# # Start-up and output-projection scheduling: loads on the sync queue, single-step RMS statistics, reordered PE blocks and feed-forward splits

A Trainium2 kernel in raw Bass, reviewed for correctness before it was run.

## The reference

~~~python
import jax, jax.numpy as jnp
from jax import lax
import numpy as np
D_MODEL = 1024
BATCH = 1
SEQ = 512
DEPTH = 1
MIX_WIDTH = D_MODEL
N_BRANCH = 3
CONV_A_K = 3
CONF_K = 31
CHUNK = 128
SGU_HEADS = 8
SGU_HEAD_DIM = MIX_WIDTH // SGU_HEADS
D_FF = 4 * D_MODEL
EPS = 1e-6
IN_COLS = 3 * MIX_WIDTH + 2 * MIX_WIDTH + 2 * MIX_WIDTH + N_BRANCH * D_MODEL
SPLITS = tuple(int(s) for s in np.cumsum([MIX_WIDTH] * 7 + [D_MODEL] * 2))
kernel_name = "hybrid_conv_sgu_gated_block"
def rms_norm(x, g):
    xf = x.astype(jnp.float32)
    y = xf * lax.rsqrt(jnp.mean(xf * xf, axis=-1, keepdims=True) + EPS)
    return (y * g.astype(jnp.float32)).astype(x.dtype)
def layer_norm(x, g, b):
    xf = x.astype(jnp.float32)
    mu = jnp.mean(xf, axis=-1, keepdims=True)
    var = jnp.mean(jnp.square(xf - mu), axis=-1, keepdims=True)
    y = (xf - mu) * lax.rsqrt(var + EPS)
    return (y * g.astype(jnp.float32) + b.astype(jnp.float32)).astype(x.dtype)
def causal_dwconv(x, w):
    k, c = w.shape
    return lax.conv_general_dilated(
        x, w[:, None, :].astype(x.dtype), window_strides=(1,), padding=[(k - 1, 0)],
        dimension_numbers=("NWC", "WIO", "NWC"), feature_group_count=c)
def spatial_gating(u, v, ln_g, ln_b, ws, bs):
    b, s, w = v.shape
    v = layer_norm(v, ln_g, ln_b).reshape(b, s // CHUNK, CHUNK, SGU_HEADS, SGU_HEAD_DIM)
    causal = jnp.tril(jnp.ones((CHUNK, CHUNK), dtype=bool))
    ws_c = jnp.where(causal[None], ws, jnp.zeros_like(ws))
    mixed = jnp.einsum("hts,bcshd->bcthd", ws_c, v) + jnp.transpose(bs)[:, :, None]
    return u * mixed.reshape(b, s, w)
def hybrid_mixer(xn, w_in, conv_a_w, conf_dw_w, conf_dw_b, conf_ln_g, conf_ln_b,
                 sgu_ln_g, sgu_ln_b, sgu_ws, sgu_b, w_branch, w_out):
    z = xn @ w_in
    a_h, a_b, a_c, c_a, c_g, s_u, s_v, g_a, g_c, g_s = jnp.split(z, SPLITS, axis=-1)
    y_a = a_b * causal_dwconv(a_c * a_h, conv_a_w)
    y_c = causal_dwconv(c_a * jax.nn.sigmoid(c_g), conf_dw_w) + conf_dw_b
    y_c = jax.nn.silu(layer_norm(y_c, conf_ln_g, conf_ln_b))
    y_s = spatial_gating(jax.nn.gelu(s_u), jax.nn.gelu(s_v), sgu_ln_g, sgu_ln_b, sgu_ws, sgu_b)
    merged = (jax.nn.sigmoid(g_a) * (y_a @ w_branch[0])
              + jax.nn.sigmoid(g_c) * (y_c @ w_branch[1])
              + jax.nn.sigmoid(g_s) * (y_s @ w_branch[2]))
    return merged @ w_out
def setup_inputs(seed: int = 0) -> dict:
    key = jax.random.key(seed)
    ks = jax.random.split(key, 24)
    n = jax.random.normal
    f32 = jnp.float32
    def gain(k, shape):
        return 1.0 + 0.05 * n(k, shape, f32)
    return {
        "x": n(ks[0], (BATCH, SEQ, D_MODEL), f32),
        "norm_mix_pre": gain(ks[1], (DEPTH, D_MODEL)),
        "norm_mix_post": gain(ks[2], (DEPTH, D_MODEL)),
        "norm_ffn_pre": gain(ks[3], (DEPTH, D_MODEL)),
        "norm_ffn_post": gain(ks[4], (DEPTH, D_MODEL)),
        "w_in": n(ks[5], (DEPTH, D_MODEL, IN_COLS), f32) * D_MODEL ** -0.5,
        "conv_a_w": n(ks[6], (DEPTH, CONV_A_K, MIX_WIDTH), f32) * CONV_A_K ** -0.5,
        "conf_dw_w": n(ks[7], (DEPTH, CONF_K, MIX_WIDTH), f32) * CONF_K ** -0.5,
        "conf_dw_b": 0.02 * n(ks[8], (DEPTH, MIX_WIDTH), f32),
        "conf_ln_g": gain(ks[9], (DEPTH, MIX_WIDTH)),
        "conf_ln_b": 0.02 * n(ks[10], (DEPTH, MIX_WIDTH), f32),
        "sgu_ln_g": gain(ks[11], (DEPTH, MIX_WIDTH)),
        "sgu_ln_b": 0.02 * n(ks[12], (DEPTH, MIX_WIDTH), f32),
        "sgu_ws": n(ks[13], (DEPTH, SGU_HEADS, CHUNK, CHUNK), f32) * CHUNK ** -0.5,
        "sgu_b": 1.0 + 0.1 * n(ks[14], (DEPTH, SGU_HEADS, CHUNK), f32),
        "w_branch": n(ks[15], (DEPTH, N_BRANCH, MIX_WIDTH, D_MODEL), f32) * MIX_WIDTH ** -0.5,
        "w_out": n(ks[16], (DEPTH, D_MODEL, D_MODEL), f32) * D_MODEL ** -0.5,
        "w_ff1": n(ks[17], (DEPTH, D_MODEL, D_FF), f32) * D_MODEL ** -0.5,
        "w_ff2": n(ks[18], (DEPTH, D_FF, D_MODEL), f32) * D_FF ** -0.5,
    }
def reference(x, norm_mix_pre, norm_mix_post, norm_ffn_pre, norm_ffn_post, w_in, conv_a_w,
              conf_dw_w, conf_dw_b, conf_ln_g, conf_ln_b, sgu_ln_g, sgu_ln_b, sgu_ws, sgu_b,
              w_branch, w_out, w_ff1, w_ff2):
    for l in range(DEPTH):
        h = rms_norm(x, norm_mix_pre[l])
        m = hybrid_mixer(h, w_in[l], conv_a_w[l], conf_dw_w[l], conf_dw_b[l], conf_ln_g[l],
                         conf_ln_b[l], sgu_ln_g[l], sgu_ln_b[l], sgu_ws[l], sgu_b[l],
                         w_branch[l], w_out[l])
        x = x + rms_norm(m, norm_mix_post[l])
        h = rms_norm(x, norm_ffn_pre[l])
        f = jnp.square(jax.nn.relu(h @ w_ff1[l])) @ w_ff2[l]
        x = x + rms_norm(f, norm_ffn_post[l])
    return x
_drawn_inputs = setup_inputs
def setup_inputs(seed=0):
    import zlib
    import numpy as np
    out = dict(_drawn_inputs(seed))
    spreads = {}
    factors = {'conf_dw_b': 4.471,
     'conf_ln_g': 2.931,
     'conf_ln_b': 8.0,
     'sgu_ln_g': 4.687,
     'sgu_ln_b': 8.0}
    for name, (base, spread) in spreads.items():
        noise = np.random.default_rng([zlib.crc32(name.encode()), seed]).standard_normal(out[name].shape)
        drawn = base * np.exp(spread * noise) if base else spread * noise
        out[name] = __import__('jax').numpy.asarray(drawn.astype(out[name].dtype))
    for name, factor in factors.items():
        out[name] = (out[name] * factor).astype(out[name].dtype)
    return out
~~~

## The kernel before

This version passed the check below.

Parts that the change does not touch are left out, as marked.

~~~python
from contextlib import ExitStack
import concourse.bass as bass
from concourse import mybir
F32 = mybir.dt.float32
F32R = mybir.dt.float32r
ALU = mybir.AluOpType
ACT = mybir.ActivationFunctionType
P = 128
D = 1024
SEQ = 512
KT = D // P
CH = SEQ // P
HALF = D // 2
CONV_A = 3
CONF_K = 31
PAD = CONF_K - 1
QUARTERS = 4
EPS = 1e-6
RING = 4
RAW = 2
EARLY = 3
COL_A = 0
COL_CONF = COL_A + CONV_A
COL_CONF_B = COL_CONF + CONF_K
COL_LN_G = COL_CONF_B + 1
COL_LN_B = COL_LN_G + 1
COL_SGU_G = COL_LN_B + 1
COL_SGU_B = COL_SGU_G + 1
COLS = COL_SGU_B + 1
ROW_MIX_PRE, ROW_MIX_POST, ROW_FFN_PRE, ROW_FFN_POST = range(4)
U_V = 0
U_MIX = U_V + 2 * CH
PER_TILE = 6
U_GATE = U_MIX + PER_TILE * KT
U_OUT = U_GATE + 3 * 2 * KT
U_FF = U_OUT + KT
PER_QUARTER = 2 * KT
UNITS = U_FF + QUARTERS * PER_QUARTER
TAPS_OWN = (4, 4, 3, 4)
TAPS_NEXT = (3, 3)
N_OWN, N_NEXT = sum(TAPS_OWN), sum(TAPS_NEXT)
N_LATE = CONF_K - 1 - N_OWN - N_NEXT
BLOCKS = ((0, 0), (1, 0), (0, 1), (1, 1), (2, 0), (2, 1), (3, 0), (3, 1))
class Count:
    def __init__(self, first, i=None, per=0):
        self.first, self.i, self.per = first, i, per
    def plus(self, n):
        return Count(self.first + n, self.i, self.per)
    def times(self, n, more=0):
        here = n * self.first + more
        return here if self.i is None else self.i * (n * self.per) + here
    @property
    def ring(self):
        return self.first % RING
    @property
# ... lines 56 to 60 left out
def build(nc, x_d, units_d, cols_d, rows_d, ws_d, bs_d, out_d):
    with ExitStack() as ctx:
        def sb(name, shape, dt=F32):
            return ctx.enter_context(nc.sbuf_tensor(name, shape, dt))
        def sem(name):
            return ctx.enter_context(nc.semaphore(name))
# ... lines 67 to 110 left out
        ps = ctx.enter_context(nc.psum_tensor("ps", [P, 8, 512], F32))
# ... lines 112 to 117 left out
        spatial_loaded = [sem(f"spatial_loaded{n}") for n in range(2)]
        w_hi_ready = sem("w_hi_ready")
        w_lo_ready = sem("w_lo_ready")
        unit_done = sem("unit_done")
        consts_ready = sem("consts_ready")
        cols_scaled = sem("cols_scaled")
        sumsq_ready = sem("sumsq_ready")
        meansq_step = sem("meansq_step")
        rstd_ready = sem("rstd_ready")
        x_weighted = sem("x_weighted")
        normed = sem("normed")
        turned = sem("turned")
        act_hi_ready = sem("act_hi_ready")
        act_lo_ready = sem("act_lo_ready")
        v_ready = sem("v_ready")
        bn_ready = sem("bn_ready")
        v_rstd_ready = sem("v_rstd_ready")
        v_normed = sem("v_normed")
        pads_ready = sem("pads_ready")
# ... lines 137 to 184 left out
        out_stored = sem("out_stored")
        def block_whole(engine, c, half, before, first_unit):
            if c < CH - 1:
                engine.wait_ge(block_done, before + BLOCKS.index((c, half)) + 1)
            else:
                engine.wait_ge(unit_done, first_unit + CH * (half + 1))
        block = ctx.enter_context(nc.Block())
        @block.sync
        def _(sp):
            def load(unit, slot):
                sp.dma_start(raw[:, slot, :], units_d[unit]).then_inc(raw_loaded[slot], 16)
            for slot in range(RAW):
                load(slot, slot)
            with sp.Fori(1, UNITS // RAW) as i:
                for slot in range(RAW):
                    sp.wait_ge(w_lo_ready, i * RAW + (slot - RAW + 1))
                    load(i * RAW + slot, slot)
            for c in range(CH):
                for half in range(2):
                    sp.wait_ge(out_ready, 2 * c + half + 1)
                    w = slice(half * HALF, (half + 1) * HALF)
                    sp.dma_start(out_d[c * P:(c + 1) * P, w], by_token[:, c, w]).then_inc(out_stored, 16)
            sp.wait_ge(out_stored, 16 * 2 * CH)
        @block.gpsimd
        def _(pool):
            nc.gpsimd.memset(power[:, :], -0.5).then_inc(consts_ready, 1)
            nc.gpsimd.memset(ident[:, :], 0.0).then_inc(consts_ready, 1)
            nc.gpsimd.memset(mean_of[:, :], 1.0 / D).then_inc(consts_ready, 1)
            nc.gpsimd.memset(ones[:, :].bitcast(F32), 1.0).then_inc(consts_ready, 1)
            pool.wait_ge(consts_ready, 4)
            nc.gpsimd.affine_select(out=ident[:, :], in_=ident[:, :], compare_op=ALU.not_equal,
                                    fill=1.0, base=0, pattern=[[-1, P]],
                                    channel_multiplier=1).then_inc(consts_ready, 1)
            steps = 0
            def inverse_rms(n, column, halves=False):
                nonlocal steps
                pool.wait_ge(sumsq_ready, column + 1 + halves)
                total = sumsq[:, column:column + 1]
                if halves:
                    nc.gpsimd.tensor_tensor(meansq[:, n:n + 1], total, sumsq[:, column + 1:column + 2],
                                            ALU.add).then_inc(meansq_step, 1)
                    steps += 1
                    pool.wait_ge(meansq_step, steps)
                    total = meansq[:, n:n + 1]
                nc.gpsimd.tensor_scalar(meansq[:, n:n + 1], total, 1.0 / D, EPS,
                                        ALU.mult, ALU.add).then_inc(meansq_step, 1)
                steps += 1
                pool.wait_ge(meansq_step, steps)
                nc.gpsimd.tensor_tensor(rstd[:, n:n + 1], meansq[:, n:n + 1], power[:, 0:1],
                                        ALU.pow).then_inc(rstd_ready, 1)
            for c in range(CH):
                inverse_rms(c, c)
            def load_spatial(j, slot):
                pool.dma_start(ws_raw[:, slot, :], ws_d[j]).then_inc(spatial_loaded[slot], 16)
                pool.dma_start(bs_row[:, slot, :],
                               bs_d[j:j + 1, :].to_broadcast([P, P])).then_inc(spatial_loaded[slot], 16)
            def mask_spatial(slot, loads):
                pool.wait_ge(spatial_loaded[slot], loads)
                nc.gpsimd.affine_select(out=ws_raw[:, slot, :], in_=ws_raw[:, slot, :],
                                        compare_op=ALU.is_ge, fill=0.0, base=0, pattern=[[1, P]],
                                        channel_multiplier=-1).then_inc(ws_masked, 1)
            for j in range(2):
                load_spatial(j, j)
            pool.wait_ge(bn_ready, 3 * CH)
            nc.gpsimd.tensor_scalar(v_rstd[:, 0, :], mv[:, :, 1], 1.0, EPS, ALU.mult,
                                    ALU.add).then_inc(v_rstd_ready, 1)
            pool.wait_ge(v_rstd_ready, 1)
            nc.gpsimd.tensor_tensor(v_rstd[:, 1, :], v_rstd[:, 0, :], power[:, :],
                                    ALU.pow).then_inc(v_rstd_ready, 1)
            for j in range(KT):
                if j >= 2:
                    pool.wait_ge(s_step, 3 * (j - 1))
                    load_spatial(j, j % 2)
                mask_spatial(j % 2, 32 * (j // 2 + 1))
            for j in range(KT):
                pool.wait_ge(conf_tap, KT * (N_OWN + N_NEXT) + N_LATE * (j + 1))
                if j == 0:
                    pool.wait_ge(s_step, 3 * KT)
                    nc.gpsimd.tensor_copy(u_act[:, :], conf[:, j, :]).then_inc(chan_sum, 1)
                else:
                    pool.wait_ge(chan_sum, j)
                    nc.gpsimd.tensor_tensor(u_act[:, :], u_act[:, :], conf[:, j, :],
                                            ALU.add).then_inc(chan_sum, 1)
            for j in range(1, KT):
                pool.wait_ge(squared, j + 1)
                if j > 1:
                    pool.wait_ge(sq_sum, j - 1)
                nc.gpsimd.tensor_tensor(nrm[:, 0, :], nrm[:, 0, :], nrm[:, j, :],
                                        ALU.add).then_inc(sq_sum, 1)
            for c in range(CH):
                inverse_rms(CH + 2 * c, CH + 3 * c, halves=True)
                inverse_rms(CH + 2 * c + 1, CH + 3 * c + 2)
            pool.wait_ge(turned, 4 * CH)
            nc.gpsimd.memset(wide[:, :], 0.0).then_inc(wide_cleared, 1)
            for c in range(CH):
                inverse_rms(3 * CH + c, 4 * CH + 2 * c, halves=True)
        @block.scalar
        def _(act):
            def copy_hi(dst, src, scale=1.0):
                return nc.scalar.activation(dst, src, ACT.Copy, scale=scale)
            def split_hi(u, into=None, free=True):
                act.wait_ge(raw_loaded[u.raw], u.loads())
                if free and u.first >= RING:
                    act.wait_ge(unit_done, u.times(1, 1 - RING))
                copy_hi(w_hi[:, u.ring, :] if into is None else into,
                        raw[:, u.raw, :]).then_inc(w_hi_ready, 1)
            def after(u):
                act.wait_ge(unit_done, u.times(1, 1))
            def sum_squares(n, src, dump):
                nc.scalar.activation(dump, src, ACT.Square,
                                     accum_out=sumsq[:, n:n + 1]).then_inc(sumsq_ready, 1)
            def turned_hi(n, c, dst, banks):
                for g in range(2):
                    act.wait_ge(turned, 2 * n + g + 1)
                    copy_hi(dst[:, 4 * g:4 * g + 4, c * P:(c + 1) * P],
                            ps[:, banks + g, :].rearrange("p (k t) -> p k t", k=4)
                            ).then_inc(act_hi_ready, 1)
            for c in range(CH):
                act.dma_start(resid[:, c, :], x_d[c * P:(c + 1) * P, :]).then_inc(x_loaded[c], 16)
                if c == 0:
                    act.dma_start(row[0], rows_d[ROW_MIX_PRE:ROW_MIX_PRE + 1, :].to_broadcast([P, D])
                                  ).then_inc(rows_loaded, 16)
            act.dma_start(cols[:, :, :], cols_d).then_inc(cols_loaded, 16)
            for c in range(CH):
                act.wait_ge(x_loaded[c], 16)
                sum_squares(c, resid[:, c, :].rearrange("p (b n) -> p b n", b=2),
                            ps[:, 2 * c:2 * c + 2, :])
                if c >= 1:
                    turned_hi(c - 1, c - 1, a_hi, 2 * (c - 1))
                split_hi(Count(c))
            turned_hi(CH - 1, CH - 1, a_hi, 2 * (CH - 1))
            for n in range(2 * CH):
# ... lines 317 to 325 left out
            def mix_tile(u, j, b):
                tile = j.times(1)
                after(u)
                if j.first:
                    act.wait_ge(glu_ready, j.times(1))
                nc.scalar.activation(th, ps[:, 0, :], ACT.Tanh, scale=0.5).then_inc(th_ready, 1)
                split_hi(u.plus(RING))
                after(u.plus(1))
# ... lines 334 to 342 left out
                act.wait_ge(v_normed, CH)
                copy_hi(v_hi[:, :, :], by_token[:, :, bass.ds(j.times(P), P)]).then_inc(v_hi_ready, 1)
                act.wait_ge(ws_masked, j.times(1, 1))
                copy_hi(ws_hi[:, :], ws_raw[:, b, :]).then_inc(ws_hi_ready, 1)
# ... lines 347 to 356 left out
                nc.scalar.activation(y_a[:, :], prod[:, 0:SEQ], ACT.Copy,
                                     scale=cols[:, tile, COL_A:COL_A + 1]).then_inc(a_tap0, 1)
                after(u.plus(4))
                split_hi(u.plus(4 + RING))
# ... lines 361 to 375 left out
            def gate(u, n, b):
# ... lines 377 to 379 left out
                nc.scalar.activation(duo[:, b, :], ps[:, 2 * b, :], ACT.Tanh,
                                     scale=0.5).then_inc(gate_ready, 1)
                split_hi(u.plus(RING))
            def behind_branch(u):
# ... lines 384 to 393 left out
            for j in range(KT):
                u = Count(U_GATE + 2 * KT + 2 * j)
                gate(u, Count(KT + j), j % 2)
                if j in (2, 3):
                    for t in range(4 * (j - 2), 4 * (j - 1)):
                        act.wait_ge(centred, t + 1)
                        nc.scalar.activation(nrm[:, t, :], conf[:, t, :], ACT.Square).then_inc(squared, 1)
                if j == 5:
                    act.wait_ge(var_step, 2)
                    nc.scalar.activation(y_s[:, :], y_s[:, :], ACT.Sqrt).then_inc(conf_rstd, 1)
                behind_branch(u)
                for t in SILU_TILES.get(j, ()):
                    act.wait_ge(scaled, t + 1)
                    nc.scalar.activation(nrm[:, t, :], conf[:, t, :], ACT.Identity,
                                         bias=cols[:, t, COL_LN_B:COL_LN_B + 1],
                                         scale=cols[:, t, COL_LN_G:COL_LN_G + 1]).then_inc(affine, 1)
                    act.wait_ge(affine, t + 1)
                    nc.scalar.activation(conf[:, t, :], nrm[:, t, :], ACT.Tanh,
                                         scale=0.5).then_inc(silu_th, 1)
                for t in SILU_TILES.get(j, ()):
                    act.wait_ge(silu, t + 1)
                    copy_hi(b_hi[:, t, :], nrm[:, t, :], 0.5).then_inc(y_c_hi, 1)
            act.wait_ge(y_c_lo, KT)
            act.dma_start(resid[:, :, :], x_d.rearrange("(c p) n -> p c n", p=P)).then_inc(x_again, 16)
            for n, r in enumerate((ROW_MIX_POST, ROW_FFN_PRE, ROW_FFN_POST)):
                act.dma_start(row[n], rows_d[r:r + 1, :].to_broadcast([P, D])).then_inc(rows_again, 16)
            with act.Fori(0, KT // 2) as i:
                for b in range(2):
# ... lines 422 to 426 left out
                    copy_hi(c_hi[:, j.times(1), :], merged[:, j.times(1), :], 0.5).then_inc(merged_hi, 1)
                    split_hi(u.plus(1 + RING))
            for n in range(CH):
                split_hi(Count(U_OUT + CH + n), resident(a_hi, n), free=False)
            for c in range(CH):
                for half in range(2):
                    block_whole(act, c, half, 0, U_OUT)
                    sum_squares(CH + 3 * c + half, ps[:, 2 * c + half, :],
                                by_token[:, c, half * HALF:(half + 1) * HALF])
                act.wait_ge(mixed_in, 4 * c + 3)
                sum_squares(CH + 3 * c + 2, resid[:, c, :].rearrange("p (b n) -> p b n", b=2),
                            ps[:, 2 * c:2 * c + 2, :])
                if c == CH - 2:
                    for n in range(RING):
                        act.wait_ge(unit_done, U_OUT + n + 1)
                        split_hi(Count(U_FF + n), free=False)
                if c < CH - 1:
                    turned_hi(CH + c, c, b_hi, 2 * c)
            turned_hi(2 * CH - 1, CH - 1, b_hi, 2 * (CH - 1))
            def hidden_unit(u, n):
                after(u)
                if n.first % KT >= 2:
                    act.wait_ge(hidden_lo, n.times(1, -1))
                h = duo[:, n.first % 2, :]
                nc.scalar.activation(h, ps[:, n.first % KT, :], ACT.Relu).then_inc(hidden_relu, 1)
                act.wait_ge(hidden_relu, n.times(1, 1))
                nc.scalar.activation(a_hi[:, n.first % KT, :], h, ACT.Square).then_inc(hidden_hi, 1)
                split_hi(u.plus(RING))
            with act.Fori(0, QUARTERS - 1) as q:
# ... lines 456 to 471 left out
        def _(dve):
            def lo(dst, src, hi, scale=None):
                if scale is None:
                    return nc.vector.tensor_tensor(dst, src, hi, ALU.subtract)
                return nc.vector.scalar_tensor_tensor(out=dst, in0=src, scalar=scale, in1=hi,
                                                      op0=ALU.mult, op1=ALU.subtract)
            def split_lo(u, into=None, hi=None):
                dve.wait_ge(w_hi_ready, u.times(1, 1))
                lo(w_lo[:, u.ring, :] if into is None else into, raw[:, u.raw, :],
                   w_hi[:, u.ring, :] if hi is None else hi).then_inc(w_lo_ready, 1)
            def after(u):
                dve.wait_ge(unit_done, u.times(1, 1))
            def turned_lo(n, c, hi, dst, banks):
                for g in range(2):
                    dve.wait_ge(act_hi_ready, 2 * n + g + 1)
                    lo(dst[:, 4 * g:4 * g + 4, c * P:(c + 1) * P],
                       ps[:, banks + g, :].rearrange("p (k t) -> p k t", k=4),
                       hi[:, 4 * g:4 * g + 4, c * P:(c + 1) * P]).then_inc(act_lo_ready, 1)
            dve.wait_ge(rows_loaded, 16)
            for c in range(CH):
                dve.wait_ge(x_loaded[c], 16)
                nc.vector.tensor_tensor(by_token[:, c, :], resid[:, c, :], row[0],
                                        ALU.mult).then_inc(x_weighted, 1)
                dve.wait_ge(rstd_ready, c + 1)
                dve.wait_ge(x_weighted, c + 1)
                nc.vector.tensor_scalar(by_token[:, c, :], by_token[:, c, :], rstd[:, c:c + 1], None,
                                        ALU.mult).then_inc(normed, 1)
                if c >= 1:
                    turned_lo(c - 1, c - 1, a_hi, a_lo, 2 * (c - 1))
                split_lo(Count(c))
            turned_lo(CH - 1, CH - 1, a_hi, a_lo, 2 * (CH - 1))
            dve.wait_ge(cols_loaded, 16)
            taps = cols[:, :, COL_CONF:COL_CONF + CONF_K]
            nc.vector.tensor_scalar(taps, taps, 0.5, None, ALU.mult).then_inc(cols_scaled, 1)
            def statistics(half):
                for c in range(CH):
                    dve.wait_ge(v_ready, half * CH + c + 1)
                    nc.vector.bn_stats(bn[:, c, half, :],
                                       by_token[:, c, half * HALF:(half + 1) * HALF]).then_inc(bn_ready, 1)
            for n in range(2 * CH):
                u = Count(U_V + n)
# ... lines 513 to 521 left out
            for c in range(CH):
                nc.vector.tensor_scalar(by_token[:, c, :], by_token[:, c, :], mv[:, c, 0:1],
                                        v_rstd[:, 1, c:c + 1], ALU.subtract, ALU.mult).then_inc(v_normed, 1)
            nc.vector.memset(glu[:, :, 0:PAD], 0.0).then_inc(pads_ready, 1)
            nc.vector.memset(prod[:, 0:CONV_A - 1], 0.0).then_inc(pads_ready, 1)
            dve.wait_ge(pads_ready, 2)
            def conf_taps(tile, first, many, before):
                for n in range(many):
# ... lines 530 to 532 left out
                    nc.vector.scalar_tensor_tensor(
                        out=conf[:, tile, :], in0=glu[:, tile, k:k + SEQ],
                        scalar=cols[:, tile, COL_CONF + k:COL_CONF + k + 1], in1=conf[:, tile, :],
                        op0=ALU.mult, op1=ALU.add).then_inc(conf_tap, 1)
            def mix_tile(u, j, b, first):
                tile = j.times(1)
# ... lines 539 to 559 left out
                nc.vector.scalar_tensor_tensor(out=glu[:, tile, PAD:], in0=th, scalar=1.0,
                                               in1=ps[:, 1, :], op0=ALU.add,
                                               op1=ALU.mult).then_inc(glu_ready, 1)
                split_lo(u.plus(1 + RING))
                taps_next(1)
# ... lines 565 to 648 left out
            for j in range(KT):
# ... lines 650 to 657 left out
                if j == 5:
                    dve.wait_ge(stat_done, 2)
                    nc.vector.tensor_scalar(y_s[:, :], ps[:, 5, :], EPS, None, ALU.add).then_inc(var_step, 1)
                    dve.wait_ge(var_step, 1)
                    nc.vector.reciprocal(y_s[:, :], y_s[:, :]).then_inc(var_step, 1)
                for t in SILU_TILES.get(j, ()):
                    dve.wait_ge(conf_rstd, 1)
                    nc.vector.tensor_tensor(conf[:, t, :], conf[:, t, :], y_s[:, :],
                                            ALU.mult).then_inc(scaled, 1)
                add_branch(u, Count(KT + j), Count(j), j % 2)
                split_lo(u.plus(1 + RING))
                for t in SILU_TILES.get(j, ()):
                    dve.wait_ge(silu_th, t + 1)
                    nc.vector.scalar_tensor_tensor(out=nrm[:, t, :], in0=conf[:, t, :], scalar=1.0,
                                                   in1=nrm[:, t, :], op0=ALU.add,
                                                   op1=ALU.mult).then_inc(silu, 1)
                for t in SILU_TILES.get(j, ()):
                    dve.wait_ge(y_c_hi, t + 1)
# ... lines 676 to 688 left out
                split_lo(Count(U_OUT + CH + n), resident(a_lo, n), resident(a_hi, n))
            dve.wait_ge(x_again, 16)
            dve.wait_ge(rows_again, 48)
            for c in range(CH):
                for half in range(2):
                    w = slice(half * HALF, (half + 1) * HALF)
                    dve.wait_ge(sumsq_ready, CH + 3 * c + half + 1)
                    nc.vector.tensor_tensor(by_token[:, c, w], ps[:, 2 * c + half, :], row[0][:, w],
                                            ALU.mult).then_inc(mixed_in, 1)
                dve.wait_ge(rstd_ready, CH + 2 * c + 1)
                dve.wait_ge(mixed_in, 4 * c + 2)
                nc.vector.scalar_tensor_tensor(out=resid[:, c, :], in0=by_token[:, c, :],
                                               scalar=rstd[:, CH + 2 * c:CH + 2 * c + 1],
                                               in1=resid[:, c, :], op0=ALU.mult,
                                               op1=ALU.add).then_inc(mixed_in, 1)
                dve.wait_ge(mixed_in, 4 * c + 3)
                nc.vector.tensor_tensor(by_token[:, c, :], resid[:, c, :], row[1],
                                        ALU.mult).then_inc(mixed_in, 1)
                dve.wait_ge(rstd_ready, CH + 2 * c + 2)
                dve.wait_ge(mixed_in, 4 * c + 4)
                nc.vector.tensor_scalar(by_token[:, c, :], by_token[:, c, :],
                                        rstd[:, CH + 2 * c + 1:CH + 2 * c + 2], None,
                                        ALU.mult).then_inc(normed, 1)
                if c == CH - 2:
                    for n in range(RING):
                        split_lo(Count(U_FF + n))
                if c < CH - 1:
                    turned_lo(CH + c, c, b_hi, b_lo, 2 * c)
            turned_lo(2 * CH - 1, CH - 1, b_hi, b_lo, 2 * (CH - 1))
            def hidden_unit(u, n):
                place = n.first % KT
                h = duo[:, n.first % 2, :]
                after(u)
                split_lo(u.plus(RING))
                dve.wait_ge(hidden_hi, n.times(1, 1))
                nc.vector.tensor_tensor(h, h, h, ALU.mult).then_inc(hidden_sq, 1)
                dve.wait_ge(hidden_sq, n.times(1, 1))
                lo(a_lo[:, place, :], h, a_hi[:, place, :]).then_inc(hidden_lo, 1)
            dve.wait_ge(wide_cleared, 1)
            with dve.Fori(0, QUARTERS - 1) as q:
                for n in range(KT):
                    hidden_unit(Count(U_FF + n, q, PER_QUARTER), Count(n, q, KT))
                for n in range(KT):
                    u = Count(U_FF + KT + n, q, PER_QUARTER)
                    after(u)
                    if n % CH == CH - 1:
                        half = n // CH
                        for c in range(CH):
                            y = by_token[:, c, half * HALF:(half + 1) * HALF]
                            nc.vector.tensor_tensor(y, y, ps[:, half * CH + c, :],
                                                    ALU.add).then_inc(mlp_sum, 1)
                    split_lo(u.plus(RING))
            for n in range(KT):
# ... lines 742 to 746 left out
            for c in range(CH):
                for half in range(2):
                    w = slice(half * HALF, (half + 1) * HALF)
                    block_whole(dve, c, half, len(BLOCKS) - 2, UNITS - KT)
                    nc.vector.tensor_tensor(by_token[:, c, w], by_token[:, c, w],
                                            ps[:, 2 * c + half, :], ALU.add).then_inc(mlp_sum, 1)
                    if c:
                        dve.wait_ge(out_ready, 2 * c)
                    dve.wait_ge(mlp_sum, sums + 2 * c + half + 1)
                    nc.vector.tensor_tensor(weighted[:, w], by_token[:, c, w], row[2][:, w],
                                            ALU.mult).then_inc(out_weighted, 1)
                dve.wait_ge(rstd_ready, 3 * CH + c + 1)
                for half in range(2):
                    w = slice(half * HALF, (half + 1) * HALF)
                    dve.wait_ge(out_weighted, 2 * c + half + 1)
                    nc.vector.scalar_tensor_tensor(out=by_token[:, c, w], in0=weighted[:, w],
                                                   scalar=rstd[:, 3 * CH + c:3 * CH + c + 1],
                                                   in1=resid[:, c, w], op0=ALU.mult,
                                                   op1=ALU.add).then_inc(out_ready, 1)
        @block.tensor
        def _(pe):
            def products(bank, left_hi, left_lo, right_hi, right_lo, first, final):
                nc.tensor.matmul(ps[:, bank, :], left_hi, right_hi, start=first, stop=False)
                nc.tensor.matmul(ps[:, bank, :], left_hi, right_lo, start=False, stop=False)
                return nc.tensor.matmul(ps[:, bank, :], left_lo, right_hi, start=False, stop=final)
            def ready(u):
                pe.wait_ge(w_lo_ready, u.times(1, 1))
            def channel_unit(u, hi, low, bank, before_tile=None):
                ready(u)
                for k in range(KT):
# ... lines 777 to 779 left out
                    mm = products(bank, w_hi[:, u.ring, w], w_lo[:, u.ring, w], hi[:, k, :], low[:, k, :],
                                  k == 0, k == KT - 1)
                mm.then_inc(unit_done, 1)
            def token_block(c, piece, hi, low, right_hi, right_lo, bank):
                for n in range(2):
                    k = 2 * piece + n
                    t, w = slice(c * P, (c + 1) * P), slice(n * HALF, (n + 1) * HALF)
                    mm = products(bank, hi[:, k, t], low[:, k, t], right_hi[:, w], right_lo[:, w],
                                  k == 0, k == KT - 1)
                return mm
            def token_unit(u, piece, half, hi, low, before_chunk=None):
                ready(u)
                for c in range(CH):
                    if before_chunk:
                        before_chunk(c)
                    mm = token_block(c, piece, hi, low, w_hi[:, u.ring, :], w_lo[:, u.ring, :],
                                     half * CH + c)
                mm.then_inc(unit_done, 1)
            def turn(n, c, banks):
                pe.wait_ge(normed, n + 1)
                for g in range(2):
                    for k in range(4):
                        at = (4 * g + k) * P
                        mm = nc.tensor.transpose(ps[:, banks + g, k * P:(k + 1) * P],
                                                 by_token[:, c, at:at + P], ident[:, :])
                    mm.then_inc(turned, 1)
            def resident_products(first_unit, hi, low, second_hi, second_lo, before_piece, between):
                for n, (c, half) in enumerate(BLOCKS):
                    for piece in range(CH):
                        u = Count(first_unit + half * CH + piece)
                        if c == 0:
                            ready(u)
                            if half == 0:
                                before_piece(piece)
                        w = ((w_hi[:, u.ring, :], w_lo[:, u.ring, :]) if half == 0 else
                             (resident(second_hi, piece), resident(second_lo, piece)))
                        mm = token_block(c, piece, hi, low, *w, 2 * c + half)
                        if c == CH - 1:
                            mm.then_inc(unit_done, 1)
                        between(n, piece)
                    if c < CH - 1:
                        mm.then_inc(block_done, 1)
            pe.wait_ge(consts_ready, 5)
            turn(0, 0, 0)
            def first_chunks(c):
                if c + 1 < CH:
                    turn(c + 1, c + 1, 2 * (c + 1))
                pe.wait_ge(act_lo_ready, 2 * (c + 1))
            for n in range(2 * CH):
                token_unit(Count(U_V + n), n % CH, n // CH, a_hi, a_lo, first_chunks if n == 0 else None)
            with pe.Fori(0, KT // 2) as i:
                for b in range(2):
                    j = Count(b, i, 2)
                    for n in range(PER_TILE):
                        channel_unit(Count(U_MIX + PER_TILE * b + n, i, 2 * PER_TILE), a_hi, a_lo, n)
                    pe.wait_ge(v_lo_ready, j.times(1, 1))
                    pe.wait_ge(ws_lo_ready, j.times(1, 1))
                    out = ps[:, 7, 0:P]
                    nc.tensor.matmul(out, ones[:, :], ws_hi[:, :], start=True, stop=False)
                    nc.tensor.matmul(out, ones[:, :], ws_lo[:, :], start=False, stop=True)
                    for c in range(CH):
# ... lines 841 to 843 left out
                        mm = nc.tensor.matmul(out, v_lo[:, c, :], ws_hi[:, :], start=False, stop=True)
                    mm.then_inc(spatial_done, 1)
            def pair(u, hi, low, b, whole=None):
                channel_unit(u, a_hi, a_lo, 2 * b)
                if whole is not None:
                    pe.wait_ge(whole, KT)
                channel_unit(u.plus(1), hi, low, 2 * b + 1)
            with pe.Fori(0, KT // 2) as i:
                for b in range(2):
                    pair(Count(U_GATE + 2 * b, i, 4), b_hi, b_lo, b, y_a_lo)
            for j in range(KT):
                pair(Count(U_GATE + 2 * KT + 2 * j), c_hi, c_lo, j % 2, y_s_lo)
                if j == 1:
                    pe.wait_ge(chan_sum, KT)
                    nc.tensor.matmul(ps[:, 4, :], mean_of[:, :], u_act[:, :], start=True,
                                     stop=True).then_inc(stat_done, 1)
                if j == 4:
                    pe.wait_ge(sq_sum, KT - 1)
                    nc.tensor.matmul(ps[:, 5, :], mean_of[:, :], nrm[:, 0, :], start=True,
                                     stop=True).then_inc(stat_done, 1)
            first_gate = Count(U_GATE + 4 * KT)
            channel_unit(first_gate, a_hi, a_lo, 0)
            channel_unit(first_gate.plus(1), b_hi, b_lo, 1, lambda k: pe.wait_ge(y_c_lo, k + 1))
            pair(first_gate.plus(2), b_hi, b_lo, 1)
            with pe.Fori(0, KT // 2 - 1) as i:
                for b in range(2):
                    pair(Count(U_GATE + 4 * KT + 4 + 2 * b, i, 4), b_hi, b_lo, b)
            def turn_between(n, piece):
                if (n, piece) == (3, CH - 1):
                    turn(CH, 0, 0)
# ... lines 874 to 877 left out
            resident_products(U_OUT, c_hi, c_lo, a_hi, a_lo,
                              lambda piece: pe.wait_ge(merged_lo, 2 * piece + 2), turn_between)
            def early_unit(u, n, tokens):
                for k in range(KT):
# ... lines 882 to 887 left out
                return mm
            pe.wait_ge(act_lo_ready, 4 * CH - 2)
            for n in range(EARLY):
                if n == EARLY - 1:
                    turn(2 * CH - 1, CH - 1, 2 * (CH - 1))
                ready(Count(U_FF + n))
                early_unit(Count(U_FF + n), n, slice(0, (CH - 1) * P))
            pe.wait_ge(act_lo_ready, 4 * CH)
            for n in range(EARLY):
                early_unit(Count(U_FF + n), n, slice((CH - 1) * P, SEQ)).then_inc(unit_done, 1)
            def up(u, n):
                channel_unit(u, b_hi, b_lo, n)
            with pe.Fori(0, QUARTERS - 1) as q:
                for n in range(EARLY, KT):
                    up(Count(U_FF + n, q, PER_QUARTER), n)
                for n in range(KT):
                    if n < CH:
                        pe.wait_ge(hidden_lo, Count(0, q, KT).times(1, 2 * n + 2))
                    token_unit(Count(U_FF + KT + n, q, PER_QUARTER), n % CH, n // CH, a_hi, a_lo)
                for n in range(EARLY):
                    up(Count(U_FF + PER_QUARTER + n, q, PER_QUARTER), n)
            for n in range(EARLY, KT):
                up(Count(U_FF + (QUARTERS - 1) * PER_QUARTER + n), n)
            before = (QUARTERS - 1) * KT
            resident_products(UNITS - KT, a_hi, a_lo, c_hi, c_lo,
                              lambda piece: pe.wait_ge(hidden_lo, before + 2 * piece + 2),
                              lambda n, piece: None)
SILU_TILES = {5: (0,), 6: (1, 2, 3), 7: (4, 5, 6, 7)}
def resident(buffer, n):
    return buffer[:, 2 * n:2 * n + 2, :].rearrange("p k t -> p (k t)")
def kernel(x, norm_mix_pre, norm_mix_post, norm_ffn_pre, norm_ffn_post, w_in, conv_a_w, conf_dw_w,
           conf_dw_b, conf_ln_g, conf_ln_b, sgu_ln_g, sgu_ln_b, sgu_ws, sgu_b, w_branch, w_out,
           w_ff1, w_ff2):
    import numpy as np
    import concourse.bacc as bacc
    from concourse.bass_utils import run_bass_kernel_spmd
    def channel_units(w):
# ... lines 925 to 949 left out
    ins = [nc.dram_tensor(name, a.shape, F32, kind="ExternalInput").ap() for name, a in arrays.items()]
    out = nc.dram_tensor("y_out", (SEQ, D), F32, kind="ExternalOutput").ap()
# ... lines 952 to 955 left out
~~~

## The change

The change shortens the pipeline at the kernel's start and around the output projection. Input loads move to the sync queue. The 1/D of the mean square is folded into the Square activation, so the inverse RMS takes fewer Pool steps, and the first normalisation becomes one fused vector instruction. On the PE, the first value units proceed as a staircase over chunks and weight pieces as each arrives, and the resident products start the second block before the last piece of the first. The first four feed-forward weight splits are spread over the last two chunks, so they fill waits in the normalisation chain.

~~~diff
--- before.py
+++ after.py
@@ -15,8 +15,10 @@
 CONF_K = 31
 PAD = CONF_K - 1
 QUARTERS = 4
 EPS = 1e-6
+ROOT_D = 32
+assert ROOT_D ** 2 == D
 RING = 4
 RAW = 2
 EARLY = 3
 COL_A = 0
@@ -40,8 +42,11 @@
 TAPS_NEXT = (3, 3)
 N_OWN, N_NEXT = sum(TAPS_OWN), sum(TAPS_NEXT)
 N_LATE = CONF_K - 1 - N_OWN - N_NEXT
 BLOCKS = ((0, 0), (1, 0), (0, 1), (1, 1), (2, 0), (2, 1), (3, 0), (3, 1))
+BLOCK_PIECES = ([(n, piece) for n in range(2) for piece in range(CH - 1)] +
+                [(n, CH - 1) for n in range(2)] +
+                [(n, piece) for n in range(2, len(BLOCKS)) for piece in range(CH)])
 class Count:
     def __init__(self, first, i=None, per=0):
         self.first, self.i, self.per = first, i, per
     def plus(self, n):
@@ -123,9 +128,8 @@
         cols_scaled = sem("cols_scaled")
         sumsq_ready = sem("sumsq_ready")
         meansq_step = sem("meansq_step")
         rstd_ready = sem("rstd_ready")
-        x_weighted = sem("x_weighted")
         normed = sem("normed")
         turned = sem("turned")
         act_hi_ready = sem("act_hi_ready")
         act_lo_ready = sem("act_lo_ready")
@@ -192,10 +196,13 @@
         @block.sync
         def _(sp):
             def load(unit, slot):
                 sp.dma_start(raw[:, slot, :], units_d[unit]).then_inc(raw_loaded[slot], 16)
-            for slot in range(RAW):
-                load(slot, slot)
+            for c in range(CH):
+                sp.dma_start(resid[:, c, :], x_d[c * P:(c + 1) * P, :]).then_inc(x_loaded[c], 16)
+                if c < RAW:
+                    load(c, c)
+            sp.dma_start(cols[:, :, :], cols_d).then_inc(cols_loaded, 16)
             with sp.Fori(1, UNITS // RAW) as i:
                 for slot in range(RAW):
                     sp.wait_ge(w_lo_ready, i * RAW + (slot - RAW + 1))
                     load(i * RAW + slot, slot)
@@ -218,17 +225,11 @@
             steps = 0
             def inverse_rms(n, column, halves=False):
                 nonlocal steps
                 pool.wait_ge(sumsq_ready, column + 1 + halves)
-                total = sumsq[:, column:column + 1]
-                if halves:
-                    nc.gpsimd.tensor_tensor(meansq[:, n:n + 1], total, sumsq[:, column + 1:column + 2],
-                                            ALU.add).then_inc(meansq_step, 1)
-                    steps += 1
-                    pool.wait_ge(meansq_step, steps)
-                    total = meansq[:, n:n + 1]
-                nc.gpsimd.tensor_scalar(meansq[:, n:n + 1], total, 1.0 / D, EPS,
-                                        ALU.mult, ALU.add).then_inc(meansq_step, 1)
+                other = sumsq[:, column + 1:column + 2] if halves else 0.0
+                nc.gpsimd.tensor_scalar(meansq[:, n:n + 1], sumsq[:, column:column + 1], other, EPS,
+                                        ALU.add, ALU.add).then_inc(meansq_step, 1)
                 steps += 1
                 pool.wait_ge(meansq_step, steps)
                 nc.gpsimd.tensor_tensor(rstd[:, n:n + 1], meansq[:, n:n + 1], power[:, 0:1],
                                         ALU.pow).then_inc(rstd_ready, 1)
@@ -290,22 +291,18 @@
                         raw[:, u.raw, :]).then_inc(w_hi_ready, 1)
             def after(u):
                 act.wait_ge(unit_done, u.times(1, 1))
             def sum_squares(n, src, dump):
-                nc.scalar.activation(dump, src, ACT.Square,
+                nc.scalar.activation(dump, src, ACT.Square, scale=1 / ROOT_D,
                                      accum_out=sumsq[:, n:n + 1]).then_inc(sumsq_ready, 1)
             def turned_hi(n, c, dst, banks):
                 for g in range(2):
                     act.wait_ge(turned, 2 * n + g + 1)
                     copy_hi(dst[:, 4 * g:4 * g + 4, c * P:(c + 1) * P],
                             ps[:, banks + g, :].rearrange("p (k t) -> p k t", k=4)
                             ).then_inc(act_hi_ready, 1)
-            for c in range(CH):
-                act.dma_start(resid[:, c, :], x_d[c * P:(c + 1) * P, :]).then_inc(x_loaded[c], 16)
-                if c == 0:
-                    act.dma_start(row[0], rows_d[ROW_MIX_PRE:ROW_MIX_PRE + 1, :].to_broadcast([P, D])
-                                  ).then_inc(rows_loaded, 16)
-            act.dma_start(cols[:, :, :], cols_d).then_inc(cols_loaded, 16)
+            act.dma_start(row[0], rows_d[ROW_MIX_PRE:ROW_MIX_PRE + 1, :].to_broadcast([P, D])
+                          ).then_inc(rows_loaded, 16)
             for c in range(CH):
                 act.wait_ge(x_loaded[c], 16)
                 sum_squares(c, resid[:, c, :].rearrange("p (b n) -> p b n", b=2),
                             ps[:, 2 * c:2 * c + 2, :])
@@ -432,15 +429,14 @@
                 for half in range(2):
                     block_whole(act, c, half, 0, U_OUT)
                     sum_squares(CH + 3 * c + half, ps[:, 2 * c + half, :],
                                 by_token[:, c, half * HALF:(half + 1) * HALF])
+                for n in FIRST_FF_SPLITS.get(c, ()):
+                    act.wait_ge(unit_done, U_OUT + n + 1)
+                    split_hi(Count(U_FF + n), free=False)
                 act.wait_ge(mixed_in, 4 * c + 3)
                 sum_squares(CH + 3 * c + 2, resid[:, c, :].rearrange("p (b n) -> p b n", b=2),
                             ps[:, 2 * c:2 * c + 2, :])
-                if c == CH - 2:
-                    for n in range(RING):
-                        act.wait_ge(unit_done, U_OUT + n + 1)
-                        split_hi(Count(U_FF + n), free=False)
                 if c < CH - 1:
                     turned_hi(CH + c, c, b_hi, 2 * c)
             turned_hi(2 * CH - 1, CH - 1, b_hi, 2 * (CH - 1))
             def hidden_unit(u, n):
@@ -489,14 +485,12 @@
                        hi[:, 4 * g:4 * g + 4, c * P:(c + 1) * P]).then_inc(act_lo_ready, 1)
             dve.wait_ge(rows_loaded, 16)
             for c in range(CH):
                 dve.wait_ge(x_loaded[c], 16)
-                nc.vector.tensor_tensor(by_token[:, c, :], resid[:, c, :], row[0],
-                                        ALU.mult).then_inc(x_weighted, 1)
                 dve.wait_ge(rstd_ready, c + 1)
-                dve.wait_ge(x_weighted, c + 1)
-                nc.vector.tensor_scalar(by_token[:, c, :], by_token[:, c, :], rstd[:, c:c + 1], None,
-                                        ALU.mult).then_inc(normed, 1)
+                nc.vector.scalar_tensor_tensor(out=by_token[:, c, :], in0=resid[:, c, :],
+                                               scalar=rstd[:, c:c + 1], in1=row[0], op0=ALU.mult,
+                                               op1=ALU.mult).then_inc(normed, 1)
                 if c >= 1:
                     turned_lo(c - 1, c - 1, a_hi, a_lo, 2 * (c - 1))
                 split_lo(Count(c))
             turned_lo(CH - 1, CH - 1, a_hi, a_lo, 2 * (CH - 1))
@@ -694,8 +688,10 @@
                     w = slice(half * HALF, (half + 1) * HALF)
                     dve.wait_ge(sumsq_ready, CH + 3 * c + half + 1)
                     nc.vector.tensor_tensor(by_token[:, c, w], ps[:, 2 * c + half, :], row[0][:, w],
                                             ALU.mult).then_inc(mixed_in, 1)
+                for n in FIRST_FF_SPLITS.get(c, ()):
+                    split_lo(Count(U_FF + n))
                 dve.wait_ge(rstd_ready, CH + 2 * c + 1)
                 dve.wait_ge(mixed_in, 4 * c + 2)
                 nc.vector.scalar_tensor_tensor(out=resid[:, c, :], in0=by_token[:, c, :],
                                                scalar=rstd[:, CH + 2 * c:CH + 2 * c + 1],
@@ -708,11 +704,8 @@
                 dve.wait_ge(mixed_in, 4 * c + 4)
                 nc.vector.tensor_scalar(by_token[:, c, :], by_token[:, c, :],
                                         rstd[:, CH + 2 * c + 1:CH + 2 * c + 2], None,
                                         ALU.mult).then_inc(normed, 1)
-                if c == CH - 2:
-                    for n in range(RING):
-                        split_lo(Count(U_FF + n))
                 if c < CH - 1:
                     turned_lo(CH + c, c, b_hi, b_lo, 2 * c)
             turned_lo(2 * CH - 1, CH - 1, b_hi, b_lo, 2 * (CH - 1))
             def hidden_unit(u, n):
@@ -786,13 +779,11 @@
                     t, w = slice(c * P, (c + 1) * P), slice(n * HALF, (n + 1) * HALF)
                     mm = products(bank, hi[:, k, t], low[:, k, t], right_hi[:, w], right_lo[:, w],
                                   k == 0, k == KT - 1)
                 return mm
-            def token_unit(u, piece, half, hi, low, before_chunk=None):
+            def token_unit(u, piece, half, hi, low):
                 ready(u)
                 for c in range(CH):
-                    if before_chunk:
-                        before_chunk(c)
                     mm = token_block(c, piece, hi, low, w_hi[:, u.ring, :], w_lo[:, u.ring, :],
                                      half * CH + c)
                 mm.then_inc(unit_done, 1)
             def turn(n, c, banks):
@@ -803,31 +794,44 @@
                         mm = nc.tensor.transpose(ps[:, banks + g, k * P:(k + 1) * P],
                                                  by_token[:, c, at:at + P], ident[:, :])
                     mm.then_inc(turned, 1)
             def resident_products(first_unit, hi, low, second_hi, second_lo, before_piece, between):
-                for n, (c, half) in enumerate(BLOCKS):
-                    for piece in range(CH):
-                        u = Count(first_unit + half * CH + piece)
-                        if c == 0:
-                            ready(u)
-                            if half == 0:
-                                before_piece(piece)
-                        w = ((w_hi[:, u.ring, :], w_lo[:, u.ring, :]) if half == 0 else
-                             (resident(second_hi, piece), resident(second_lo, piece)))
-                        mm = token_block(c, piece, hi, low, *w, 2 * c + half)
-                        if c == CH - 1:
-                            mm.then_inc(unit_done, 1)
-                        between(n, piece)
-                    if c < CH - 1:
+                for n, piece in BLOCK_PIECES:
+                    c, half = BLOCKS[n]
+                    u = Count(first_unit + half * CH + piece)
+                    if c == 0:
+                        ready(u)
+                        if half == 0:
+                            before_piece(piece)
+                    w = ((w_hi[:, u.ring, :], w_lo[:, u.ring, :]) if half == 0 else
+                         (resident(second_hi, piece), resident(second_lo, piece)))
+                    mm = token_block(c, piece, hi, low, *w, 2 * c + half)
+                    if c == CH - 1:
+                        mm.then_inc(unit_done, 1)
+                    elif piece == CH - 1:
                         mm.then_inc(block_done, 1)
+                    between(n, piece)
+            def s_v_block(c, n):
+                u = Count(U_V + n)
+                return token_block(c, n, a_hi, a_lo, w_hi[:, u.ring, :], w_lo[:, u.ring, :], c)
             pe.wait_ge(consts_ready, 5)
             turn(0, 0, 0)
-            def first_chunks(c):
-                if c + 1 < CH:
-                    turn(c + 1, c + 1, 2 * (c + 1))
-                pe.wait_ge(act_lo_ready, 2 * (c + 1))
-            for n in range(2 * CH):
-                token_unit(Count(U_V + n), n % CH, n // CH, a_hi, a_lo, first_chunks if n == 0 else None)
+            for n in range(CH):
+                pe.wait_ge(act_lo_ready, 2 * (n + 1))
+                for older in range(n):
+                    mm = s_v_block(n, older)
+                    if n == CH - 1:
+                        mm.then_inc(unit_done, 1)
+                if 1 <= n < CH - 1:
+                    turn(n + 1, n + 1, 2 * (n + 1))
+                ready(Count(U_V + n))
+                for c in range(n + 1):
+                    mm = s_v_block(c, n)
+                if n == 0:
+                    turn(1, 1, 2)
+            mm.then_inc(unit_done, 1)
+            for n in range(CH, 2 * CH):
+                token_unit(Count(U_V + n), n % CH, n // CH, a_hi, a_lo)
             with pe.Fori(0, KT // 2) as i:
                 for b in range(2):
                     j = Count(b, i, 2)
                     for n in range(PER_TILE):
@@ -911,8 +915,9 @@
             before = (QUARTERS - 1) * KT
             resident_products(UNITS - KT, a_hi, a_lo, c_hi, c_lo,
                               lambda piece: pe.wait_ge(hidden_lo, before + 2 * piece + 2),
                               lambda n, piece: None)
+FIRST_FF_SPLITS = {CH - 2: (0, 1), CH - 1: (2, 3)}
 SILU_TILES = {5: (0,), 6: (1, 2, 3), 7: (4, 5, 6, 7)}
 def resident(buffer, n):
     return buffer[:, 2 * n:2 * n + 2, :].rearrange("p k t -> p (k t)")
 def kernel(x, norm_mix_pre, norm_mix_post, norm_ffn_pre, norm_ffn_post, w_in, conv_a_w, conf_dw_w,
~~~

## The check

The check is the build for the chip, then a run in the instruction-level simulator with its race detector on. The run must end, and the outputs must be finite and agree with the reference within bounds. The ways it can end:

A. it passes
B. a data race: two accesses to the same memory (SBUF, PSUM or DRAM) that nothing orders, a PSUM bank conflict among them
C. a semaphore race: a wait that different increments can meet, or an increment or clear that is not ordered with a wait and can change what the wait sees
D. deadlock or hang: instructions wait on each other for ever, whether the build finds the cycle, the simulator stops, or the run times out
E. NaN or inf turns up in an output or on the way
F. wrong values: finite, but they differ from the reference by more than the check allows
G. a read of memory that was never written or still holds another tile's data, or an access out of bounds
H. the build refuses the kernel: no space, an operand or instruction that the hardware rules do not allow, or a check of the builder such as low-precision accumulation
I. the chip stops the program with an error

## The review, before the run

**Value units on PE.** The staircase issues these blocks (chunk, piece):
- n=0: (0,0)
- n=1: (1,0), (0,1), (1,1)
- n=2: (2,0), (2,1), then piece 2 for chunks 0–2
- n=3: (3,0), (3,1), (3,2), then piece 3 for chunks 0–3

Every bank sees pieces 0,1,2,3 in order, so `k == 0` opens each group once and `k == KT - 1` closes it. The open groups sit in separate banks, which the Trainium skill's PSUM page treats as independent.

`unit_done` rises at (3,0), (3,1), (3,2) and after the loop: four increments. Each is on the last block that reads its weight ring slot, so unit 4's split cannot overwrite live weights.

**Banks during start-up.** Transposes use banks 0–1, 2–3, 4–5 and 6–7. Bank 1 is first written after `act_lo_ready` 4, bank 2 after 6 and bank 3 after 8. Each count implies that both engines have read the transposes held there. The ACT dump into `ps[:, 2*c:2*c+2, :]` precedes `turn(c)` through `sumsq_ready`, `rstd_ready` and `normed`.

**Start-up deadlock.** PE at n needs `turned_lo(n)`, which follows `normed` n+2 for n<3. `turn(1)` ends n=0, `turn(2)` falls in n=1 and `turn(3)` in n=2. ACT and DVE at trip c need only `turn(c-1)`. `split_hi(2)` needs load 2, which needs `w_lo_ready` 1 from trip 0. No cycle.

**Sync queue.** Each `x_loaded[c]` still gets one 16. Raw slots get one initial load each, and the loop waits are unchanged. `cols_loaded` is still awaited by DVE.

**Statistics.** (x/32)² = x²/1024 exactly in scale. `inverse_rms` adds the optional second half and EPS, waiting for `column + 1 + halves`. `steps` now rises once per call, matching one `meansq_step` increment. A pointer scalar with an fp32 immediate fits the scalar-operand rules. The final statistics call is among the omitted lines; it is consistent if it uses `sum_squares`.

**Fused normalisation.** `rows_loaded`, `x_loaded` and `rstd_ready` cover its three inputs. The dropped `x_weighted` guarded only the removed intermediate.

**Resident products.** Block 1, in bank 2, now starts after piece 2 of block 0 rather than after piece 3.
- Output projection: `merged_lo` is only 6 at that point, while tile 7's gate uses banks 2 and 3. ACT's Tanh of bank 2 precedes `split_hi(u.plus(RING))` with u=102, which is unit 106 = `U_OUT+2`. The `ready` at (0,2) waits for `w_lo_ready` 107, so that Tanh is finished. Pieces 0–2 of block (1,0) read merged tiles 0–5, which count 6 covers. Bank 3 is first written at n=3, after `merged_lo` 8.
- Last quarter: `hidden_lo` at `before + 6` shows that hidden banks 0–5 were read, bank 2 included.
- `block_done` still rises in `BLOCKS` order, six per use, and bank accumulation order holds.

**Feed-forward splits.** At c=2, ACT waits for `unit_done` `U_OUT+1` and `U_OUT+2`, then overwrites ring slots 0 and 1. Their last use is block (3,0), pieces 0 and 1. Block (3,1) uses resident weights. ACT and DVE both split 0,1 and then 2,3, so the `w_hi_ready` and `w_lo_ready` counts stay aligned. `early_unit` 2 needs `w_lo_ready` 115, and DVE supplies it before `normed` 8, so `turn(7)` does not block it.

**Least trust.** ACT now needs `unit_done` `U_OUT+2` before chunk 2's second sum of squares, and hence before `normed` 7. A `turn(CH+2, …)` placed at (6,0) or earlier would be a cycle. That placement is in omitted lines. `turn(CH, 0, 0)` comes a whole block after its chunk ends; the same spacing gives (6,3) or later, which is safe.

Chances: A 0.87, B 0.04, C 0.01, D 0.03, E 0.005, F 0.02, G 0.005, H 0.015, I 0.005.

Forecast: A

## The result

The version passed the check.

## Which parts matter

Each of these was run through the same check:

- the change without its part at lines 127 to 230 (from `x_weighted = sem("x_weighted")`) of the kernel before: deadlocked ("DeadlockException: Deadlock detected! / simulate(): machine quiescent with 41 timeline(s) still parked — deadlock: /   core 0 I-107: parked on SemWait { wait: SyncWait { sync_type: semaphore, id: 117, ant_name: Some("sumsq_ready"), wait_mode: sem_ge_imm, wait_value: Some(1), wait_reg: None }, receive_overhead_ns: 35 }")
- the change without its part at lines 294 to 307 (from `nc.scalar.activation(dump, src, ACT.Square,`) of the kernel before: failed with a data race ("RaceCondition: Single-core race (core 0) / WRITE(conf) without proper synchronization with prior op WRITE(conf) that updates x_loaded0 to 16, but this WRITE only waited on x_loaded0 >= 0. Both are SDMA packets (numbered per (queue, engine) ring, over the whole run, in the order their producers registered them): prior is packets on HWDGE queue of SP (qSPDynamicHW) engines 0,1,2,3,4,5,6,7,8,9,10,11,12,13,14,15 (#0 on engine 0); current is packets on HWDGE queue of Activation (qActDynamicHW) engines 0,1,2,3,4,5,6,7,8,9,10,11,12,13,14,15 (#0 on engine 0): di")

## Why

The evidence is one passing run plus two runs with a part left out.

**Load handoff.** The `x` and `cols` loads leave the ACT queue and join the sync queue, as `sp.dma_start(resid[:, c, :], ...)` and `sp.dma_start(cols[:, :, :], cols_d)`. The two edits are one move.
- Without the part at lines 127 to 230, neither queue issues those loads. Pool's first `inverse_rms(c, c)` waits for `sumsq_ready` 1. The increment comes from ACT's first `sum_squares`, which stands after `act.wait_ge(x_loaded[c], 16)`, and no DMA raises that semaphore. The tool quotes a wait for `sumsq_ready` 1 and names no engine; that it is Pool's, and the chain behind it, are read from the code.
- Without the part at lines 294 to 307, both queues load. The tool reports two unordered DMA writes from the SP and Activation queues, tied to `x_loaded0`. It names the storage `conf`. The declaration is left out, so that `resid` shares it is inferred.

**Scale of the statistics.** Each of these two parts also holds one half of the 1/D change: `scale=1 / ROOT_D` in the Square, and the loss of `1.0 / D` from `inverse_rms`. Taking only one would have given a mean square off by a factor of 1024. Both runs stopped earlier, so that effect was not run.

**Staircase.** Chunk n's blocks start after `pe.wait_ge(act_lo_ready, 2 * (n + 1))`. Bank n takes its first product there, when both readers of transposes 0 to n are done. Each bank takes pieces 0 to 3 in order, so its accumulation opens and closes once. `unit_done` rises on blocks (3,0), (3,1), (3,2) and (3,3), each the last reader of its weight slot. An increment on an earlier chunk would have let a later split overwrite a slot still in use (not run).

**Resident products.** Block 1 now enters bank 2 when `merged_lo` is known to be only 6, where the old order had 8.
- The last gate's `ps[:, 2 * b, :]` read, with b = 1, precedes the ACT split of unit 106, by the printed `gate` helper; ACT's call for this last gate is in left-out lines.
- `ready` on unit `U_OUT + 2` waits for `w_lo_ready` 107, which follows that split.
- Pieces 0 to 2 read merged tiles 0 to 5, which the count 6 covers.
- Bank 3 takes its first product of the output projection after `merged_lo` 8.
- In the last quarter, `hidden_lo` at `before + 6` covers hidden banks 0 to 5.

Starting block 1 before piece 2 would have lost the wait on unit 106 (not run).

**Feed-forward splits.** `FIRST_FF_SPLITS` gives units 0 and 1 at chunk 2, and 2 and 3 at chunk 3, to ACT and DVE alike. ACT waits for `unit_done` `U_OUT + n + 1`, raised by block (3,0), the last user of that ring slot. In DVE's order the first two splits stand before `normed` 7. The PE therefore must not reach the transpose that waits for `normed` 7 before block (3,0), piece 1. That placement is in left-out lines. The run ended, so it is compatible.

**Fused normalisation.** `rows_loaded`, `x_loaded[c]` and `rstd_ready` cover its three inputs.

**Not settled.** The staircase, the block order, the splits and the fused instruction had no run of their own, so their safety rests on the whole run and this trace. Nothing shown tells whether the kernel became faster.

## On a chip

The pass leaves open whether the new order saves time on a chip, since no timing is shown. It also leaves open how far ScalarE's table-based functions differ there from the simulator's values: the Trainium skill's page "ScalarE: Activation LUTs" gives table error budgets, but no chip run of this kernel is shown.

## The review in hindsight

The forecast was right. The step that carried most weight was "Block 1, in bank 2, now starts after piece 2 of block 0 rather than after piece 3". There the review saw that the old guard of `merged_lo` 8 no longer stands in front of bank 2. It found the replacement by counting: gate unit 102, split of unit 106, `w_lo_ready` 107.

"Each `x_loaded[c]` still gets one 16" is the check that the two part-left-out runs bear on: with no load the run deadlocked, with two it raced. The review gave it one clause and did not say that the sync and ACT edits depend on each other.

Its place of least trust, the transpose behind `normed` 7, was a sound choice. The cycle condition it named is correct, and the run that ended closes it.

## What to carry to other kernels

When a DMA moves from one queue to another, count its issuers over the whole program: with neither queue issuing it, this kernel deadlocked, and with both, it raced. When blocks are reordered, look for waits that used to stand in front of a bank or buffer and now come later, and find by number which remaining wait covers it. Where a constant such as 1/D moves between engines, check both ends together.
